# A change to a kernel

A Trainium2 kernel in raw Bass. Each change is traced through the code before it is run; then its result is given, and at the end why.

## The inputs

From the reference program:

~~~python
D_MODEL = 1024
BATCH = 1
SEQ = 256
DEPTH = 2
ROPE_THETA = 500000.0
NORM_EPS = 1e-6
QBLOCK = 128
N_BRANCH = 3
MLA_HEADS = 8
MLA_NOPE = 64
MLA_ROPE = 32
MLA_V = 64
MLA_Q_RANK = 384
MLA_KV_RANK = 256
HEAD_DIM = 64
PARTIAL_ROT_DIM = HEAD_DIM // 4
DIL_CONFIGS = ((128, 1), (512, 4), (2048, 16))
DIL_GROUPS = len(DIL_CONFIGS)
DIL_HEADS = 6
DIFF_HEADS = 4
D_FF = 2816
CONV_WIDTH = 3
GATE_COLS = N_BRANCH * D_MODEL
MLA_COLS = MLA_Q_RANK + MLA_KV_RANK + MLA_ROPE
DIL_COLS = DIL_GROUPS * 3 * DIL_HEADS * HEAD_DIM
DIFF_COLS = 3 * DIFF_HEADS * 2 * HEAD_DIM
IN_COLS = GATE_COLS + MLA_COLS + DIL_COLS + DIFF_COLS
SPLITS = [GATE_COLS, GATE_COLS + MLA_COLS, GATE_COLS + MLA_COLS + DIL_COLS]
MLA_OUT = MLA_HEADS * MLA_V
DIL_OUT = DIL_HEADS * HEAD_DIM
DIFF_OUT = DIFF_HEADS * 2 * HEAD_DIM
kernel_name = 'hybrid_mla_dilated_diff_encoder'
_drawn_inputs = setup_inputs
def setup_inputs(seed: int = 0) -> dict:
    key = jax.random.key(seed)
    ks = jax.random.split(key, 24)
    f32 = jnp.float32
    def nrm(k, shape, scale):
        return jax.random.normal(k, shape, f32) * scale
    def gain(k, n):
        return 1.0 + 0.02 * jax.random.normal(k, (DEPTH, n), f32)
    x = jax.random.normal(ks[0], (BATCH, SEQ, D_MODEL), f32)
    positions = jnp.arange(SEQ, dtype=jnp.int32)[None, :] + jax.random.randint(ks[1], (BATCH, 1), 0, 1024, dtype=jnp.int32)
    return {
        'x': x,
        'positions': positions,
        'attn_pre_norm': gain(ks[2], D_MODEL),
        'w_in': nrm(ks[3], (DEPTH, D_MODEL, IN_COLS), D_MODEL ** -0.5),
        'mla_q_norm': gain(ks[4], MLA_Q_RANK),
        'mla_w_uq': nrm(ks[5], (DEPTH, MLA_Q_RANK, MLA_HEADS * (MLA_NOPE + MLA_ROPE)), MLA_Q_RANK ** -0.5),
        'mla_kv_norm': gain(ks[6], MLA_KV_RANK),
        'mla_w_ukv': nrm(ks[7], (DEPTH, MLA_KV_RANK, MLA_HEADS * (MLA_NOPE + MLA_V)), MLA_KV_RANK ** -0.5),
        'diff_lambda': nrm(ks[8], (DEPTH, 4, HEAD_DIM), 0.1),
        'diff_subln': gain(ks[9], 2 * HEAD_DIM),
        'w_branch_mla': nrm(ks[10], (DEPTH, MLA_OUT, D_MODEL), MLA_OUT ** -0.5),
        'w_branch_dil': nrm(ks[11], (DEPTH, DIL_OUT, D_MODEL), DIL_OUT ** -0.5),
        'w_branch_diff': nrm(ks[12], (DEPTH, DIFF_OUT, D_MODEL), DIFF_OUT ** -0.5),
        'w_out': nrm(ks[13], (DEPTH, D_MODEL, D_MODEL), D_MODEL ** -0.5),
        'attn_post_norm': gain(ks[14], D_MODEL),
        'ffn_pre_norm': gain(ks[15], D_MODEL),
        'w_up': nrm(ks[16], (DEPTH, D_MODEL, 2 * D_FF), D_MODEL ** -0.5),
        'ffn_conv': nrm(ks[17], (DEPTH, CONV_WIDTH, 2 * D_FF), CONV_WIDTH ** -0.5),
        'w_down': nrm(ks[18], (DEPTH, D_FF, D_MODEL), D_FF ** -0.5),
        'ffn_post_norm': gain(ks[19], D_MODEL),
    }
def setup_inputs(seed=0):
    import zlib
    import numpy as np
    out = dict(_drawn_inputs(seed))
    spreads = {}
    factors = {'mla_q_norm': 8.0,
     'mla_kv_norm': 8.0,
     'ffn_post_norm': 3.623,
     'diff_lambda': 3.863,
     'diff_subln': 8.0}
    for name, (base, spread) in spreads.items():
        noise = np.random.default_rng([zlib.crc32(name.encode()), seed]).standard_normal(out[name].shape)
        drawn = base * np.exp(spread * noise) if base else spread * noise
        out[name] = __import__('jax').numpy.asarray(drawn.astype(out[name].dtype))
    for name, factor in factors.items():
        out[name] = (out[name] * factor).astype(out[name].dtype)
    return out
~~~

## The kernel

This version passes the check below. Parts that the changes do not touch are left out, as marked.

~~~python
from contextlib import ExitStack
import math
import numpy as np
import concourse.bass as bass
from concourse import mybir
F32 = mybir.dt.float32
F32R = mybir.dt.float32r
BF16 = mybir.dt.bfloat16
I32 = mybir.dt.int32
ALU = mybir.AluOpType
ACT = mybir.ActivationFunctionType
AX = mybir.AxisListType
P = 128
D = 1024
SEQ = 256
DEPTH = 2
NT = SEQ // P
KD = D // P
EPS = 1e-6
MLA_H, NOPE, ROPE, MLA_V = 8, 64, 32, 64
QK_M = NOPE + ROPE
# ... lines 22 to 25 left out
D_FF = 2816
# ... lines 27 to 30 left out
MLA_SCALE = float(QK_M) ** -0.5
SCALE = float(HD) ** -0.5
MASKED = -(2.0 ** 100)
# ... lines 34 to 43 stand in the diff
    for c in range(2):
        pieces += [("mla", c, k, 4, 336) for k in (0, 4)]
    pieces += [("diff", 0, k, 4, 512) for k in (0, 4)]
    pieces += [("diff", 1, 0, 4, 512), ("uq", 0, 0, 3, 384), ("diff", 1, 4, 4, 512), ("uq", 1, 0, 3, 384)]
    pieces += [("diff", 2, 0, 4, 512), ("ukv", 0, 0, 2, 512), ("diff", 2, 4, 4, 512), ("ukv", 1, 0, 2, 512)]
# ... lines 49 to 57 left out
    for u in range(NU + 1):
        if u < NU:
            pieces += [("up", 2 * u, 0, 8, 256), ("up", 2 * u + 1, 0, 8, 256)]
        if u > 0:
            pieces += [("down", u - 1, 0, 2, 1024)]
    return pieces
PIECES = plan_pieces()
NPIECE = len(PIECES)
# ... lines 66 to 72 stand in the diff
    if kind in ("uq", "ukv") or (k0 + nk == 8 and ((kind == "diff" and c < 2) or (kind == "dil" and c % 3 < 2))):
        return 2
# ... lines 75 to 78 left out
def plan_steps():
# ... lines 80 to 128 left out
    assert not waiting
    s.append(("tp", 26))
    w()
    s.append(("tp", 27))
    w()
    s.append(("pv", 10))
    while n < PIECES.index(("out", 0, 0, 4, 512)):
        w()
# ... lines 137 to 143 stand in the diff
    return s
STEPS = plan_steps()
# ... lines 146 to 152 left out
    for n, (kind, c, k0, nk, cols) in enumerate(PIECES):
# ... lines 154 to 162 left out
TILES, FIRST_TILE = plan_tiles()
NTILE = len(TILES)
assert NTILE % NB == 0
BY_DVE = ("bmla", "bdiff", "bdil", "out", "down")
GROUP_END = {}
# ... lines 168 to 172 left out
        GROUP_END[_m] = _n
NFULL = NTILE - len(GROUP_END)
def completing_piece(m):
    kind, c = TILES[m][0:2]
    return max(n for n, x in enumerate(PIECES) if x[0] == kind and (kind == "down" or x[1] == c))
DONE_ORDER = sorted(range(NTILE), key=lambda m: (completing_piece(m), m))
def full_count(m):
    return sum(1 for x in DONE_ORDER[:DONE_ORDER.index(m) + 1] if x not in GROUP_END)
def emptied(n):
    who = "dve" if TILES[n][0] in BY_DVE else "act"
    if TILES[n][0] in ("out", "down"):
# ... lines 184 to 189 stand in the diff
          if kind in ("uq", "ukv") or (kind == "diff" and c < 2) or (kind == "dil" and c % 3 < 2)]
STAGE_OF = {n: s for s, n in enumerate(STAGED)}
# ... lines 192 to 200 stand in the diff
    out, rest = [], 2 * math.pi
    for _ in range(3):
# ... lines 203 to 210 left out
def build_trunk(nc, a, out):
    with ExitStack() as ctx:
        def sb(name, shape, dt=F32, scope=ctx):
            return scope.enter_context(nc.sbuf_tensor(name, shape, dt))
        def sem(name):
            return ctx.enter_context(nc.semaphore(name))
        sb("pad_512", [P, 96])
# ... lines 218 to 226 stand in the diff
        cosT = sb("cosT", [P, NT, 16])
        sinT = sb("sinT", [P, NT, 16])
        par_all = sb("par_all", [P, DEPTH, NPAR])
# ... lines 230 to 237 left out
        roots = sb("roots", [P, 6])
        sb("pad_512_b", [P, 32])
        with ExitStack() as one:
# ... lines 241 to 244 left out
            mla_seq = sb("mla_seq", [P, NT, 704], scope=one)
# ... lines 246 to 255 left out
        with ExitStack() as two:
# ... lines 257 to 260 left out
            merged = sb("merged", [P, NT, D], scope=two)
            sb("pad_merged", [P, 256], scope=two)
            sb("pad_two", [P, NT * DIL_G * 384 + SRING * 512], scope=two)
            xn = sb("x_normed", [P, NT, D], scope=two)
# ... lines 265 to 286 left out
        bank = [ctx.enter_context(nc.psum_tensor(f"bank{i}", [P, 512], F32)) for i in range(8)]
# ... lines 288 to 300 left out
        rinv = small[:, 48:52]
        rstd_attn = small[:, 52:54]
# ... lines 303 to 309 stand in the diff
        turn_full, turn_hi, turn_emptied = sem("turn_full"), sem("turn_hi"), sem("turn_emptied")
        t_full, t_emptied = sem("t_full"), sem("t_emptied")
        score_full, max_done, exp_done, probs_ready = sem("score_full"), sem("max_done"), sem("exp_done"), sem("probs_ready")
        o_full, o_hi, o_emptied = sem("o_full"), sem("o_hi"), sem("o_emptied")
        diff_rows, diff_hi, diff_lo = sem("diff_rows"), sem("diff_hi"), sem("diff_lo")
        squares, rstd_done = sem("squares"), sem("rstd_done")
        ffn_squares, xn_done = sem("ffn_squares"), sem("xn_done")
        lat_squares, lat_normed = sem("lat_squares"), sem("lat_normed")
        attn_means, latent_means, latent_roots = sem("attn_means"), sem("latent_means"), sem("latent_roots")
        head_means, head_roots = sem("head_means"), sem("head_roots")
        means_ready, roots_ready = sem("means_ready"), sem("roots_ready")
        merged_ready = sem("merged_ready")
        post_squares, x_ready = sem("post_squares"), sem("x_ready")
        conv_mid, conv_done = sem("conv_mid"), sem("conv_done")
        gelu_done, g_ready, g_hi_done, g_lo_done = sem("gelu_done"), sem("g_ready"), sem("g_hi_done"), sem("g_lo_done")
        gain_landed = sem("gain_landed")
        x_landed = sem("x_landed")
        positions_landed, parameters_landed, par_turned = sem("positions_landed"), sem("parameters_landed"), sem("par_turned")
        attn_gain_landed = sem("attn_gain_landed")
        lambda_landed = sem("lambda_landed")
        ident_ready, distance_ready, class_ready, masks_ready = sem("ident_ready"), sem("distance_ready"), sem("class_ready"), sem("masks_ready")
# ... lines 331 to 339 left out
        def weight_source(l, kind, c, k0, nk, cols):
            if kind in ("mla", "diff", "dil", "gate"):
                c0 = {"mla": MLA0 + 336 * c, "diff": DIFF0 + 512 * c, "dil": DIL0 + 384 * c, "gate": 512 * c}[kind]
                src = a["w_in"]
            elif kind == "uq":
                src, c0 = a["mla_w_uq"], 384 * c
            elif kind == "ukv":
                src, c0 = a["mla_w_ukv"], 512 * c
            elif kind in ("bmla", "bdil", "bdiff"):
                src, c0 = a["w_branch_" + kind[1:]], 0
            elif kind == "out":
                src, c0 = a["w_out"], 512 * c
            elif kind == "up":
                src, c0 = a["w_up"], (c % 2) * D_FF + 256 * (c // 2)
            else:
# ... lines 355 to 363 stand in the diff
            return cols.rearrange("p (r j) -> p r j", r=4)
        def own_order2(cols):
            return cols.rearrange("p (c j r) -> p c r j", c=2, r=4)
        def by_class2(cols):
            return cols.rearrange("p (c r j) -> p c r j", c=2, r=4)
        def class_rows(dram):
            view = dram[0].rearrange("(j r) d -> r j d", r=4)
# ... lines 371 to 379 stand in the diff
                    s = slice(h * 512, h * 512 + 512)
                    part, t_of, dst = class_rows(out)[2 * t + r_odd]
                    eng.wait_ge(x_ready, X_START + 8 * DEPTH - 4 + 2 * t + h + 1)
                    eng.dma_start(dst[:, s], x[part, t_of, s]).then_inc(out_landed, 16)
        block = ctx.enter_context(nc.Block())
        @block.sync
        def _(sp):
            for t in range(NT):
                for h in range(2):
# ... lines 389 to 403 stand in the diff
        def _(pool):
            nc.gpsimd.memset(ident[:], 0.0)
# ... lines 406 to 432 left out
            def rope(view, heads, first, half, t):
                step = 16 // half
# ... lines 435 to 446 left out
            for l in range(DEPTH):
# ... lines 448 to 486 left out
                for j in range(6):
                    pool.wait_ge(means_ready, l * 6 + (j + 1))
                    nc.gpsimd.tensor_tensor(roots[:, j:j + 1], mean_squares[:, j:j + 1], minus_half[:], ALU.pow).then_inc(roots_ready, 1)
        @block.scalar
        def _(act):
            act.sem_inc(t_emptied, BASE)
# ... lines 493 to 501 left out
                nc.scalar.activation(cosT[:], turns[:], ACT.Sin).then_inc(tables, 1)
            def lambda_exps():
# ... lines 504 to 513 stand in the diff
                if n == 0:
                    act.wait_ge(rstd_done, l + 1)
                src = bank[n % NB]
                wait_tile(act, l, n)
                if n in STAGE_OF:
# ... lines 519 to 521 left out
                    dst = stage[:, s % SRING, :]
# ... lines 523 to 541 left out
            def empty_t(l, key):
# ... lines 543 to 546 left out
                if what == "tq":
                    kind, c, h, t = TILES[STAGED[i]]
                    rows = slice(t * P, (t + 1) * P)
                    if kind == "uq" or kind == "ukv":
                        dst = (mla_qT if kind == "uq" else mla_kT)[0:QK_M, 4 * c:4 * c + 4, rows]
                        nc.scalar.activation(dst, T_BANK[0:QK_M, :].rearrange("p (h q) -> p h q", h=4), ACT.Copy,
                                             scale=MLA_SCALE if kind == "uq" else 1.0).then_inc(t_emptied, 1)
                    elif kind == "diff":
                        dst = (diff_qT if c == 0 else diff_kT)[:, :, rows]
                        nc.scalar.activation(dst, T_BANK[:].rearrange("p (h q) -> p h q", h=4), ACT.Copy,
                                             scale=SCALE if c == 0 else 1.0).then_inc(t_emptied, 1)
                    else:
                        dst = (dil_qT if c % 3 == 0 else dil_kT)[:, :, c // 3, rows]
                        nc.scalar.activation(dst, T_BANK[:, 0:384].rearrange("p (h q) -> p h q", h=3), ACT.Copy,
                                             scale=SCALE if c % 3 == 0 else 1.0).then_inc(t_emptied, 1)
                elif what == "tp":
                    if i < 16:
                        g, qt, part = i // 2, i % 2, 0
                        freed = g - 4
                    else:
                        pair, qt, part = dil_place(i)
# ... lines 568 to 575 left out
                    else:
                        nc.scalar.activation(probsT[:, slot, :, qt * P:qt * P + P], T_BANK[:].rearrange("p (b q) -> p b q", b=4),
                                             ACT.Copy).then_inc(t_emptied, 1)
                else:
                    nc.scalar.activation(diff_o[:, i, :], T_BANK[:], ACT.Copy, scale=par_all[:, l, G_SUB:G_SUB + 1]).then_inc(t_emptied, 1)
                    act.wait_ge(t_emptied, BASE + l * NTB + (n + 1))
                    nc.scalar.activation(diff_oT[:, 0, :, i * P:i * P + P], diff_o[:, i, :].rearrange("p (h q) -> p h q", h=4),
                                         ACT.Copy).then_inc(diff_hi, 1)
            def empty_turn(l, what):
# ... lines 585 to 588 left out
                for b, (k0, nk) in enumerate(TURN_BANKS[what]):
# ... lines 590 to 592 left out
                    if what == "attn" and l == 0 and b == 3:
                        split_hi(l, 1)
                    act.wait_ge(turn_full, l * NTURN + (m + 1))
                    src = bank[4 + b]
                    if what == "merged":
# ... lines 598 to 610 stand in the diff
                act.wait_ge(x_ready, X_START + l * 8)
                for t in range(NT):
                    last = nc.scalar.activation(xn[:, t, :], x[:, t, :], ACT.Square, scale=1.0 / 32, accum_out=ss[:, 2 * t:2 * t + 1])
                last.then_inc(squares, 1)
            def post_square(l, which, t, h):
                wait_tile(act, l, post_tile(which, t, h))
                nc.scalar.activation(xn[:, t, h * 512:h * 512 + 512], bank[post_tile(which, t, h) % NB][:], ACT.Square, scale=1.0 / 32,
                                     accum_out=ss[:, 4 + 2 * t + h:5 + 2 * t + h]).then_inc(post_squares, 1)
            def pre_square(l, t):
                for h in range(2):
                    act.wait_ge(x_ready, l * 8 + (X_START + 2 * t + h + 1))
# ... lines 622 to 632 stand in the diff
                for step in STEPS:
                    what = step[0]
                    if what == "pre":
# ... lines 636 to 640 left out
                    elif what == "lambda":
                        act.dma_start(post_gain[:], a["attn_post_norm"][l, :].partition_broadcast(P)).then_inc(gain_landed, 16)
                        if l == 0:
# ... lines 644 to 659 stand in the diff
                                post_square(l, 1, t, h)
                    elif what == "latent":
# ... lines 662 to 687 left out
                    elif what == "pv":
                        g = step[1]
                        if g < 4 or g >= 8:
                            act.wait_ge(o_full, l * NPV + (g + 1))
                            if g < 4:
                                nc.scalar.activation(mla_oT[:, g, 0, :], O_BANK[:, 0:SEQ], ACT.Copy).then_inc(o_hi, 1)
                            else:
                                nc.scalar.activation(dil_oT[:, g - 8, 0, :], O_BANK[:, 0:SEQ], ACT.Copy).then_inc(o_hi, 1)
# ... lines 696 to 709 stand in the diff
                                ch = 22 * b + 2 * u + j
                                last = nc.scalar.activation(conv[:, u % 2, b, j * SEQ:(j + 1) * SEQ],
                                                            bank[4 + c % 4][:, j * SEQ:(j + 1) * SEQ], ACT.Copy,
                                                            scale=par_all[:, l, 44 + ch:45 + ch])
                            last.then_inc(conv_mid, 1)
                            if c % 2 == 1:
                                act.wait_ge(conv_done, BASE + l * 2 * NU + c)
# ... lines 717 to 723 stand in the diff
                            for m in range(f, f + tiles_of(n)):
                                empty_tile(l, m)
            store_rows(act, 1)
# ... lines 727 to 733 stand in the diff
            V.memset(table_seed[:], 0.0).then_inc(seeded, 1)
            inv = np.power(500000.0, -np.arange(0, ROPE, 2, dtype=np.float64) / ROPE).astype(np.float32)
# ... lines 736 to 738 left out
            V.tensor_copy(par_all[:, :, PRE_A:PRE_A + 8], bank[0][:, 0:16].rearrange("p (l c) -> p l c", l=DEPTH)).then_inc(par_ready, 1)
# ... lines 740 to 766 left out
            def other_classes():
# ... lines 768 to 772 left out
                V.tensor_scalar(other_class, other_class, 0.0, MASKED, ALU.is_gt, ALU.mult).then_inc(class_ready, 1)
# ... lines 774 to 785 left out
            def lambda_parameters():
                dve.wait_ge(lam_exps, 1)
                for l in range(DEPTH):
                    V.tensor_scalar(par_all[:, l, G_SUB:G_SUB + 1], par_all[:, l, G_SUB:G_SUB + 1], 1.0 - lambda_init(l), None, ALU.mult)
# ... lines 790 to 799 stand in the diff
                    if what == "attn" and l == 0 and b == 1:
                        split_lo(l, 0)
                    if what == "attn" and l == 0 and b == 3:
                        split_lo(l, 1)
                    dve.wait_ge(turn_hi, l * NTURN + (m + 1))
                    src = bank[4 + b]
                    if what == "merged":
                        last = V.scalar_tensor_tensor(out=hT_lo[:, k0:k0 + 2, :], in0=src[:].rearrange("p (k q) -> p k q", k=2), scalar=0.5,
# ... lines 808 to 821 stand in the diff
                    dve.wait_ge(t_full, l * NTB + (T_OF[("tp", 2 * p - 1)] + 1))
                    if p == 8:
# ... lines 824 to 890 left out
            def mean(key, first):
                V.tensor_scalar(mean_squares[:, ROOT[key]:ROOT[key] + 1], ss[:, first:first + 1], ss[:, first + 1:first + 2], EPS,
                                ALU.add, ALU.add).then_inc(means_ready, 1)
# ... lines 894 to 908 left out
            def empty_branch(l, n):
                kind = PIECES[n][0]
                f = first_of(n)
                for m in range(f, f + 4):
                    h, t = TILES[m][2:4]
                    s = slice(h * 512, h * 512 + 512)
                    g0 = {"bmla": 0, "bdil": D, "bdiff": 2 * D}[kind] + h * 512
# ... lines 916 to 927 left out
            for l in range(DEPTH):
                if l:
                    split_lo(l, 0)
                for step in STEPS:
# ... lines 932 to 941 left out
                    elif what == "lambda" and l == 0:
                        lambda_sums()
# ... lines 944 to 951 stand in the diff
                        for t in range(NT):
# ... lines 953 to 961 stand in the diff
                            if t == 0:
                                dve.wait_ge(gain_landed, (l * 2 + 2) * 16)
# ... lines 964 to 987 left out
                    elif what == "td":
                        t = step[1]
                        dve.wait_ge(diff_hi, l * 2 + (t + 1))
                        V.tensor_tensor(diff_oT[:, 1, :, t * P:t * P + P], diff_o[:, t, :].rearrange("p (h q) -> p h q", h=4),
                                        diff_oT[:, 0, :, t * P:t * P + P].bitcast(F32), ALU.subtract).then_inc(diff_lo, 1)
# ... lines 993 to 999 stand in the diff
                        elif kind == "out" and c == 0 and k0 == 4:
                            dve.wait_ge(gain_landed, (l * 2 + 1) * 16)
                            for t in range(NT):
                                post_gained(l, 0, t, 0)
                        elif kind == "up":
                            u, b = c // 2, c % 2
                            dve.wait_ge(conv_mid, l * 2 * NU + (c + 1))
                            for j in range(2):
                                ch = 22 * b + 2 * u + j
                                o = j * SEQ
                                cv, src = conv[:, u % 2, b, :], bank[4 + c % 4]
# ... lines 1011 to 1019 left out
                            if c % 2 == 1:
                                dve.drain()
                                dve.wait_ge(gelu_done, l * NU + (u + 1))
                                V.tensor_tensor(conv[:, u % 2, 1, :], conv[:, u % 2, 1, :], conv[:, u % 2, 0, :], ALU.mult).then_inc(g_ready, 1)
                                dve.wait_ge(g_hi_done, l * NU + (u + 1))
                                V.tensor_tensor(by_class2(g_lo[:, u % 2, :]), own_order2(conv[:, u % 2, 1, :]),
                                                by_class2(g_hi[:, u % 2, :].bitcast(F32)), ALU.subtract).then_inc(g_lo_done, 1)
# ... lines 1027 to 1033 stand in the diff
                    PE.transpose(into, ident[:], ident[:])
            keep_clock(WARM_UP, bank[7][:, 0:P])
# ... lines 1036 to 1052 left out
            def rows(hi, lo, k, t):
                return hi[:, k, t * P:(t + 1) * P], lo[:, k, t * P:(t + 1) * P]
            def lhs_of(kind, c, k, t):
# ... lines 1056 to 1065 left out
                if kind == "bdil":
                    return dil_oT[:, k, 0, t * P:(t + 1) * P], dil_oT[:, k, 1, t * P:(t + 1) * P]
# ... lines 1068 to 1080 stand in the diff
                    pe.wait_ge(hi_done, 1)
                    for kk, t in left[0:4]:
                        wait_turned(0, "mla", 0, kk)
# ... lines 1084 to 1095 stand in the diff
                    if (kk, t) == (7, 0):
                        last.then_inc(tile_full, 1)
                last.then_inc(piece_used, 1)
            def use_piece(l, n):
                if l == 0 and n < 2:
# ... lines 1101 to 1119 stand in the diff
                    last.then_inc(piece_used, 1)
                    return
                halves = 2 if cols == 1024 else 1
                width = cols // halves
# ... lines 1124 to 1130 left out
                if kind == "bmla" or kind == "bdil":
                    pe.wait_ge(o_emptied, BASE + l * NPV + (4 if kind == "bmla" else NPV))
                if kind == "bdiff":
                    pe.wait_ge(diff_lo, l * 2 + 2)
                for m in range(f, f + NT * halves):
                    h, t = TILES[m][2:4]
                    if start:
                        if m >= NB:
# ... lines 1139 to 1141 left out
                            else:
                                pe.wait_ge(tile_emptied_dve, BASE + l * N_DVE + count)
# ... lines 1144 to 1150 stand in the diff
                            if m == f:
                                wait_turned(l, kind, c, kk)
                            last = passes(bank[m % NB][:, 0:width], lhs_of(kind, c, kk, t),
                                          hi[:, k, h * 512:h * 512 + width], lo[:, k, h * 512:h * 512 + width],
                                          start and k == 0 and part == parts[0], stop and k == p_nk - 1 and part == n)
                        if m == f + NT * halves - 1:
                            last.then_inc(piece_used, 1)
                    if stop and m not in GROUP_END:
                        last.then_inc(tile_full, 1)
            def turn(l, what):
                before = TURN_BEFORE[what]
                if what == "attn":
                    pe.wait_ge(conv_done, BASE + l * 2 * NU)
                else:
                    pe.wait_ge(turn_emptied, l * NTURN + before)
# ... lines 1166 to 1168 left out
                if what == "merged":
                    pe.wait_ge(o_emptied, BASE + l * NPV + NPV)
                    pe.wait_ge(t_emptied, BASE + l * NTB + NTB)
# ... lines 1172 to 1176 left out
                for b, t in order:
                    k0, nk = banks[b]
                    h = b // 2
                    if b == 0 and what in WAITS and (l or what != "attn"):
                        keep_clock(WAITS[what][t], bank[7][:, 3 * P:4 * P])
                    if b % 2 == 0:
# ... lines 1183 to 1193 stand in the diff
                    if t == NT - 1:
# ... lines 1195 to 1200 stand in the diff
                if key == ("tq", 0):
                    pe.wait_ge(turn_emptied, l * NTURN + 7)
                return t_bank(n)
            def wait_heads(l, i):
# ... lines 1205 to 1211 left out
                pe.wait_ge(t_emptied, BASE + l * NTB + (last + 1))
            def scores(l, p):
# ... lines 1214 to 1235 left out
                else:
                    pair, qt = dil_place(2 * p)[0:2]
                    q = slice(qt * P, qt * P + P)
                    for g in range(DIL_G):
                        cols = slice(0, SEQ) if g == 0 else slice(P + g * P, 2 * P + g * P)
# ... lines 1241 to 1246 left out
            def products(l, g):
# ... lines 1248 to 1265 left out
                else:
                    pair = g - 8
# ... lines 1268 to 1280 left out
            for l in range(DEPTH):
                for step in STEPS:
                    what = step[0]
                    if what == "turn":
# ... lines 1285 to 1290 stand in the diff
                        scores(l, step[1])
                    elif what == "pv":
                        products(l, step[1])
                    elif what == "tq":
                        s = step[1]
                        T_BANK = wait_t(l, step)
# ... lines 1297 to 1306 left out
                    elif what == "tp":
                        i = step[1]
                        T_BANK = wait_t(l, step)
# ... lines 1310 to 1320 left out
ROOT = {key: j for j, key in enumerate(((0, 0), ("pre", 0), (0, 1), ("pre", 1), (1, 0), (1, 1)))}
def post_tile(which, t, h):
    return NTILE - 4 + 2 * t + h if which else NTILE - 8 + 2 * h + t
def first_of(n):
    kind, c = PIECES[n][0:2]
# ... lines 1326 to 1346 left out
~~~

## The check

Each version is built for the chip and then run in the instruction-level simulator with its race detector on. The run must end, and the outputs must be finite and agree with the reference within bounds. A version can fail by a data race, a semaphore race, a deadlock, NaN or inf, wrong values, a read of memory that it has not written, or a refusal by the build. The simulator fills memory that was never written with NaN and refuses most reads of bytes that still belong to an earlier tile.

## Change 1, to the kernel above

~~~diff
--- before.py
+++ after.py
@@ -34,10 +34,11 @@
 NB = 4
 X_START = 4
 BASE = 1
-WAITS = {"attn": (4, 14, 22), "ffn": (12, 24, 6)}
+WAITS = {"attn": (4, 14, 22)}
 WARM_UP = 12
 WARM_UP_LOAD = 14
-RING = 3
+HI_RING = 4
+LOW_RING = 5
 NU = D_FF // 256
 def plan_pieces():
     pieces = []
@@ -66,7 +67,6 @@
 OUT0 = PIECES.index(("out", 0, 0, 4, 512))
 UP0 = PIECES.index(("up", 0, 0, 8, 256))
 JOINED = [PIECES.index(("bdil", 0, 0, 2, 1024)), PIECES.index(("out", 1, 0, 4, 512))]
-assert NPIECE % RING == 0
 K_TOTAL = {"mla": 8, "diff": 8, "uq": 3, "ukv": 2, "dil": 8, "gate": 8, "bmla": 4, "bdiff": 4, "bdil": 3, "out": 8}
 def staged_by(n):
     kind, c, k0, nk, _ = PIECES[n]
@@ -137,7 +137,7 @@
     s.append(("turn", "merged"))
     for _ in range(4):
         w()
-    s += [("mid",), ("turn", "ffn")]
+    s.append(("mid",))
     while n < NPIECE:
         w()
     s.append(("end",))
@@ -184,6 +184,8 @@
         while n + 1 < NTILE and TILES[n + 1][0] == TILES[n][0]:
             n += 1
     return who, sum(1 for m in DONE_ORDER[:DONE_ORDER.index(n) + 1] if (TILES[m][0] in BY_DVE) == (who == "dve"))
+def emptied_by_dve(m):
+    return sum(1 for x in DONE_ORDER[:DONE_ORDER.index(m) + 1] if TILES[x][0] in BY_DVE)
 N_DVE = sum(1 for x in TILES if x[0] in BY_DVE)
 N_ACT = NTILE - N_DVE
 STAGED = [n for n, (kind, c, h, t) in ((n, TILES[n]) for n in DONE_ORDER)
@@ -192,9 +194,9 @@
 NSTAGE = len(STAGED)
 SRING = 4
 TURN_BANKS = {"attn": [(0, 2), (2, 2), (4, 2), (6, 2)], "merged": [(0, 2), (2, 2), (4, 2), (6, 2)],
-              "ffn": [(0, 2), (2, 2), (4, 2), (6, 2)], "latent": [(0, 2), (2, 2), (4, 1)]}
+              "latent": [(0, 2), (2, 2), (4, 1)]}
 TURN_BEFORE = {"attn": 0, "latent": 4, "merged": 7, "ffn": 11}
-NTURN = 15
+NTURN = 19
 NPAR = 3 * FT * 2 + 22 + 1
 PRE_A, PRE_F, G_Q, G_KV, G_SUB, LAM = 132, 140, 148, 151, 153, 154
 def pieces_2pi():
@@ -218,9 +220,10 @@
         x = sb("x_rows", [P, NT, D])
         hT_hi = sb("hT_hi", [P, KD, SEQ], F32R)
         hT_lo = sb("hT_lo", [P, KD, SEQ], F32R)
-        raw = sb("w_raw", [P, RING, 2048])
-        w_hi = sb("w_hi", [P, RING, 2048], F32R)
-        w_lo = sb("w_lo", [P, RING, 2048], F32R)
+        with ExitStack() as under:
+            raw = sb("w_raw", [P, LOW_RING, 2048], scope=under)
+        w_low = sb("w_low", [P, LOW_RING, 2048], F32R)
+        w_hi = sb("w_hi", [P, HI_RING, 2048], F32R)
         post_gain = sb("post_gain", [P, D])
         ident = sb("ident", [P, P])
         mask = sb("mask", [P, NT, 512], BF16)
@@ -303,7 +306,7 @@
         half_rstd = small[:, 54:56]
         distance = rope_a[:, 0:P].bitcast(I32)
         other_class = rope_b[:, 0:P]
-        raw_landed = [sem(f"raw_landed{i}") for i in range(RING)]
+        raw_landed = [sem(f"raw_landed{i}") for i in range(LOW_RING)]
         hi_done, lo_done, piece_used = sem("hi_done"), sem("lo_done"), sem("piece_used")
         tile_full, tile_emptied_act, tile_emptied_dve = sem("tile_full"), sem("tile_emptied_act"), sem("tile_emptied_dve")
         roped = sem("roped")
@@ -355,9 +358,12 @@
                 src, c0, k0 = a["w_down"], 0, 2 * c
             view = src.rearrange("l (k p) n -> l p k n", p=P)
             return view[l, :, k0:k0 + nk, c0:c0 + cols]
-        def cut(buf, n):
+        def flat(buf, l, n):
             nk, cols = PIECES[n][3:5]
-            return buf[:, n % RING, 0:nk * cols].rearrange("p (k n) -> p k n", k=nk)
+            ring = HI_RING if buf is w_hi else LOW_RING
+            return buf[:, (l * NPIECE + n) % ring, 0:nk * cols]
+        def cut(buf, l, n):
+            return flat(buf, l, n).rearrange("p (k n) -> p k n", k=PIECES[n][3])
         def own_order(cols):
             return cols.rearrange("p (j r) -> p r j", r=4)
         def by_class(cols):
@@ -371,9 +377,13 @@
             return [(slice(64 * (r % 2), 64 * (r % 2) + 64), r // 2, view[r]) for r in range(4)]
         def wait_tile(eng, l, m):
             if m in GROUP_END:
-                eng.wait_ge(piece_used, l * NPIECE + (RING + GROUP_END[m] + 1))
+                eng.wait_ge(piece_used, l * NPIECE + (HI_RING + GROUP_END[m] + 1))
             else:
                 eng.wait_ge(tile_full, l * NFULL + full_count(m))
+        def turned_bank(t, k):
+            return bank[((0, 1, 6, 7), (2, 3, 0, 1))[t][k // 2]][:, (k % 2) * P:(k % 2 + 1) * P]
+        def tile_tokens(cols, t):
+            return cols.rearrange("p (j r) -> p j r", r=4)[:, :, 2 * t:2 * t + 2]
         def store_rows(eng, r_odd):
             for t in range(NT):
                 for h in range(2):
@@ -389,15 +399,15 @@
                     sp.dma_start(x[64 * h:64 * h + 64, t, :], tokens[h, :, t, :]).then_inc(x_landed, 16)
             for l in range(DEPTH):
                 for n, piece in enumerate(PIECES):
-                    if l or n >= RING:
-                        sp.wait_ge(lo_done, l * NPIECE + (n + 1))
-                    if l == 0 and n == RING + 3:
+                    if l or n >= LOW_RING:
+                        sp.wait_ge(piece_used, l * NPIECE + (HI_RING + n + 1 - LOW_RING))
+                    if l == 0 and n == 6:
                         for gain in GAINS[1:]:
                             sp.dma_start(*gain_rows(*gain)).then_inc(parameters_landed, 16)
                         sp.dma_start(par_rows[:, 0:3 * DEPTH, :],
                                      a["ffn_conv"].rearrange("l t (c p) -> c (l t) p", p=P)).then_inc(parameters_landed, 16)
                     sp.sem_inc(slot_claimed, 1)
-                    sp.dma_start(cut(raw, n), weight_source(l, *piece)).then_inc(raw_landed[n % RING], 16)
+                    sp.dma_start(cut(raw, l, n), weight_source(l, *piece)).then_inc(raw_landed[(l * NPIECE + n) % LOW_RING], 16)
             store_rows(sp, 0)
             sp.wait_ge(out_landed, 16 * 4 * 2)
         @block.gpsimd
@@ -504,10 +514,10 @@
                 act.wait_ge(lam_sums, 1)
                 nc.scalar.activation(lam_exp[:], lam_sum[:], ACT.Exp).then_inc(lam_exps, 1)
             def split_hi(l, n):
-                nk, cols = PIECES[n][3:5]
-                act.wait_ge(raw_landed[n % RING], (l * (NPIECE // RING) + (n // RING + 1)) * 16)
+                g = l * NPIECE + n
+                act.wait_ge(raw_landed[g % LOW_RING], (g // LOW_RING + 1) * 16)
                 act.wait_ge(piece_used, l * NPIECE + (n + 1))
-                nc.scalar.activation(w_hi[:, n % RING, 0:nk * cols], raw[:, n % RING, 0:nk * cols], ACT.Copy).then_inc(hi_done, 1)
+                nc.scalar.activation(flat(w_hi, l, n), flat(raw, l, n), ACT.Copy).then_inc(hi_done, 1)
             def empty_tile(l, n):
                 kind, c, h, t = TILES[n]
                 rstd = rstd_attn[:, t:t + 1]
@@ -598,13 +608,18 @@
                         last = nc.scalar.activation(hT_hi[:, k0:k0 + 2, :], src[:].rearrange("p (k q) -> p k q", k=2), ACT.Copy, scale=0.5)
                     else:
                         dst = latT_hi if what == "latent" else hT_hi
-                        g0 = {"attn": PRE_A, "ffn": PRE_F, "latent": G_Q}[what]
+                        g0 = {"attn": PRE_A, "latent": G_Q}[what]
                         for k in range(nk):
-                            col, from_bank = dst[:, k0 + k, :], src[:, k * SEQ:(k + 1) * SEQ]
-                            if what == "ffn":
-                                col, from_bank = own_order(col), by_class(from_bank)
-                            last = nc.scalar.activation(col, from_bank, ACT.Copy,
+                            last = nc.scalar.activation(dst[:, k0 + k, :], src[:, k * SEQ:(k + 1) * SEQ], ACT.Copy,
                                                         scale=par_all[:, l, g0 + k0 + k:g0 + k0 + k + 1])
+                    last.then_inc(turn_hi, 1)
+            def ffn_hi(l, t, pairs):
+                for pair in pairs:
+                    m = TURN_BEFORE["ffn"] + 4 * t + pair
+                    act.wait_ge(turn_full, l * NTURN + (m + 1))
+                    for k in (2 * pair, 2 * pair + 1):
+                        last = nc.scalar.activation(tile_tokens(hT_hi[:, k, :], t), turned_bank(t, k).rearrange("p (h j) -> p j h", h=2), ACT.Copy,
+                                                    scale=par_all[:, l, PRE_F + k:PRE_F + k + 1])
                     last.then_inc(turn_hi, 1)
             def pre_attn(l):
                 act.wait_ge(x_landed, 16 * 4)
@@ -622,11 +637,6 @@
                     last = nc.scalar.activation(xn[:, t, h * 512:h * 512 + 512], x[:, t, h * 512:h * 512 + 512], ACT.Square, scale=1.0 / 32,
                                                 accum_out=ss[:, 2 * t + h:2 * t + h + 1])
                 last.then_inc(ffn_squares, 1)
-            def pre_scale(l, t):
-                act.wait_ge(roots_ready, l * 6 + (ROOT["pre", t] + 1))
-                for h in range(2):
-                    s = slice(h * 512, h * 512 + 512)
-                    nc.scalar.activation(xn[:, t, s], x[:, t, s], ACT.Copy, scale=roots[:, ROOT["pre", t]:ROOT["pre", t] + 1]).then_inc(xn_done, 1)
             for l in range(DEPTH):
                 if l:
                     split_hi(l, 0)
@@ -644,16 +654,14 @@
                             lambda_exps()
                     elif what == "turn":
                         empty_turn(l, step[1])
-                        if step[1] == "ffn":
-                            split_hi(l, UP0 + 1)
                     elif what == "mid":
                         post_square(l, 0, 0, 1)
                         pre_square(l, 0)
                         post_square(l, 0, 1, 1)
-                        pre_scale(l, 0)
+                        ffn_hi(l, 0, range(4))
                         pre_square(l, 1)
                         act.dma_start(post_gain[:], a["ffn_post_norm"][l, :].partition_broadcast(P)).then_inc(gain_landed, 16)
-                        pre_scale(l, 1)
+                        ffn_hi(l, 1, range(4))
                     elif what == "end":
                         for t in range(NT):
                             for h in range(2):
@@ -696,14 +704,14 @@
                     elif what == "w":
                         n = step[1]
                         kind, c, k0, nk, cols = PIECES[n]
-                        if n + 2 < NPIECE and n != UP0 - 1:
+                        if n + 2 < NPIECE:
                             split_hi(l, n + 2)
                         if kind == "out" and c == 0 and k0 == 4:
                             for t in range(NT):
                                 post_square(l, 0, t, 0)
                         if kind == "up":
                             u, b = c // 2, c % 2
-                            act.wait_ge(piece_used, l * NPIECE + (RING + n + 1))
+                            act.wait_ge(piece_used, l * NPIECE + (HI_RING + n + 1))
                             if u >= 2:
                                 act.wait_ge(g_lo_done, l * NU + (u - 1))
                             for j in range(2):
@@ -717,7 +725,7 @@
                                 nc.scalar.activation(conv[:, u % 2, 0, :], conv[:, u % 2, 0, :], ACT.Gelu_apprx_tanh).then_inc(gelu_done, 1)
                                 act.wait_ge(g_ready, l * NU + (u + 1))
                                 if u >= 2:
-                                    act.wait_ge(piece_used, l * NPIECE + (RING + PIECES.index(("down", u - 2, 0, 2, 1024)) + 1))
+                                    act.wait_ge(piece_used, l * NPIECE + (HI_RING + PIECES.index(("down", u - 2, 0, 2, 1024)) + 1))
                                 nc.scalar.activation(by_class2(g_hi[:, u % 2, :]), own_order2(conv[:, u % 2, 1, :]), ACT.Copy).then_inc(g_hi_done, 1)
                         elif kind != "down" and k0 + nk == K_TOTAL[kind] and kind not in BY_DVE:
                             f = first_of(n)
@@ -727,7 +735,6 @@
         @block.vector
         def _(dve):
             V = nc.vector
-            V.sem_inc(lo_done, RING)
             for started in (tile_emptied_dve, conv_done, o_emptied):
                 V.sem_inc(started, BASE)
             V.sem_inc(x_ready, X_START)
@@ -790,10 +797,8 @@
                     V.tensor_scalar(par_all[:, l, LAM:LAM + 1], lam_exp[:, l, 1:2], lam_exp[:, l, 0:1], -lambda_init(l), ALU.subtract, ALU.add)
                 dve.drain()
             def split_lo(l, n):
-                nk, cols = PIECES[n][3:5]
-                s = slice(0, nk * cols)
                 dve.wait_ge(hi_done, l * NPIECE + (n + 1))
-                V.tensor_tensor(w_lo[:, n % RING, s], raw[:, n % RING, s], w_hi[:, n % RING, s].bitcast(F32), ALU.subtract).then_inc(lo_done, 1)
+                V.tensor_tensor(flat(w_low, l, n), flat(raw, l, n), flat(w_hi, l, n).bitcast(F32), ALU.subtract).then_inc(lo_done, 1)
             def empty_turn(l, what):
                 for b, (k0, nk) in enumerate(TURN_BANKS[what]):
                     m = TURN_BEFORE[what] + b
@@ -808,14 +813,28 @@
                                                       in1=hT_hi[:, k0:k0 + 2, :].bitcast(F32), op0=ALU.mult, op1=ALU.subtract)
                     else:
                         hi, lo = (latT_hi, latT_lo) if what == "latent" else (hT_hi, hT_lo)
-                        g0 = {"attn": PRE_A, "ffn": PRE_F, "latent": G_Q}[what]
+                        g0 = {"attn": PRE_A, "latent": G_Q}[what]
                         for k in range(nk):
-                            lo_k, hi_k, from_bank = lo[:, k0 + k, :], hi[:, k0 + k, :].bitcast(F32), src[:, k * SEQ:(k + 1) * SEQ]
-                            if what == "ffn":
-                                lo_k, hi_k, from_bank = own_order(lo_k), own_order(hi_k), by_class(from_bank)
-                            last = V.scalar_tensor_tensor(out=lo_k, in0=from_bank, scalar=par_all[:, l, g0 + k0 + k:g0 + k0 + k + 1],
-                                                          in1=hi_k, op0=ALU.mult, op1=ALU.subtract)
+                            last = V.scalar_tensor_tensor(out=lo[:, k0 + k, :], in0=src[:, k * SEQ:(k + 1) * SEQ],
+                                                          scalar=par_all[:, l, g0 + k0 + k:g0 + k0 + k + 1],
+                                                          in1=hi[:, k0 + k, :].bitcast(F32), op0=ALU.mult, op1=ALU.subtract)
                     last.then_inc(turn_emptied, 1)
+            def ffn_lo(l, t, pairs):
+                for pair in pairs:
+                    m = TURN_BEFORE["ffn"] + 4 * t + pair
+                    dve.wait_ge(turn_hi, l * NTURN + (m + 1))
+                    for k in (2 * pair, 2 * pair + 1):
+                        last = V.scalar_tensor_tensor(out=tile_tokens(hT_lo[:, k, :], t), in0=turned_bank(t, k).rearrange("p (h j) -> p j h", h=2),
+                                                      scalar=par_all[:, l, PRE_F + k:PRE_F + k + 1],
+                                                      in1=tile_tokens(hT_hi[:, k, :], t).bitcast(F32), op0=ALU.mult, op1=ALU.subtract)
+                    last.then_inc(turn_emptied, 1)
+            def pre_scale(l, t):
+                dve.wait_ge(ffn_squares, l * NT + (t + 1))
+                mean(("pre", t), 2 * t)
+                dve.wait_ge(roots_ready, l * 6 + (ROOT["pre", t] + 1))
+                for h in range(2):
+                    s = slice(h * 512, h * 512 + 512)
+                    V.tensor_scalar(xn[:, t, s], x[:, t, s], roots[:, ROOT["pre", t]:ROOT["pre", t] + 1], None, ALU.mult).then_inc(xn_done, 1)
             def negmax_of(l, p):
                 if p >= 8:
                     dve.wait_ge(score_full, l * 28 + (2 * p + 2))
@@ -944,8 +963,6 @@
                         lambda_parameters()
                     elif what == "turn":
                         empty_turn(l, step[1])
-                        if step[1] == "ffn":
-                            split_lo(l, UP0 + 1)
                         if step[1] == "merged":
                             split_lo(l, OUT0 + 1)
                     elif what == "mid":
@@ -953,9 +970,13 @@
                             dve.wait_ge(post_squares, l * 8 + (t + 3))
                             mean((0, t), 4 + 2 * t)
                             post_gained(l, 0, t, 1)
+                            if t == 1:
+                                ffn_lo(l, 0, (0, 1))
                             post_add(l, 0, t)
-                            dve.wait_ge(ffn_squares, l * NT + (t + 1))
-                            mean(("pre", t), 2 * t)
+                            if t == 1:
+                                ffn_lo(l, 0, (2, 3))
+                            pre_scale(l, t)
+                        ffn_lo(l, 1, range(4))
                     elif what == "end":
                         for t in range(NT):
                             dve.drain()
@@ -993,7 +1014,7 @@
                     elif what == "w":
                         n = step[1]
                         kind, c, k0, nk, cols = PIECES[n]
-                        if n + 2 < NPIECE and n not in (OUT0 - 1, UP0 - 1):
+                        if n + 2 < NPIECE and n != OUT0 - 1:
                             split_lo(l, n + 2)
                         if kind in ("bmla", "bdiff", "bdil") and k0 + nk == K_TOTAL[kind]:
                             empty_branch(l, n)
@@ -1027,7 +1048,7 @@
         @block.tensor
         def _(pe):
             PE = nc.tensor
-            pe.sem_inc(piece_used, RING)
+            pe.sem_inc(piece_used, HI_RING)
             pe.wait_ge(ident_ready, 1)
             def keep_clock(steps, into):
                 for _ in range(steps):
@@ -1068,13 +1089,13 @@
                 u = c
                 return g_hi[:, u % 2, k * SEQ + t * P:k * SEQ + t * P + P], g_lo[:, u % 2, k * SEQ + t * P:k * SEQ + t * P + P]
             def wait_turned(l, kind, c, k):
-                what = {"mla": "attn", "uq": "latent", "ukv": "latent", "out": "merged", "up": "ffn"}.get(kind)
+                what = {"mla": "attn", "uq": "latent", "ukv": "latent", "out": "merged"}.get(kind)
                 if what is None or c != 0:
                     return
                 kk = k + 3 if kind == "ukv" else k
                 pe.wait_ge(turn_emptied, l * NTURN + (TURN_BEFORE[what] + kk // 2 + 1))
             def use_first(n):
-                hi, lo = cut(w_hi, n), cut(w_lo, n)
+                hi, lo = cut(w_hi, 0, n), cut(w_low, 0, n)
                 k0, cols = PIECES[n][2], PIECES[n][4]
                 left = [(k0 + k, t) for k in range(4) for t in range(NT)]
                 if n == 0:
@@ -1084,12 +1105,12 @@
                         a_hi, a_lo = rows(hT_hi, hT_lo, kk, t)
                         PE.matmul(bank[t][:, 0:cols], a_lo, hi[:, kk, :], start=kk == 0, stop=False)
                         PE.matmul(bank[t][:, 0:cols], a_hi, hi[:, kk, :], start=False, stop=False)
-                    pe.wait_ge(lo_done, 1 + RING)
+                    pe.wait_ge(lo_done, 1)
                     for kk, t in left[0:4]:
                         PE.matmul(bank[t][:, 0:cols], hT_hi[:, kk, t * P:(t + 1) * P], lo[:, kk, :], start=False, stop=False)
                     left = left[4:]
                 else:
-                    pe.wait_ge(lo_done, n + 1 + RING)
+                    pe.wait_ge(lo_done, n + 1)
                 for kk, t in left:
                     wait_turned(0, "mla", 0, kk)
                     last = passes(bank[t][:, 0:cols], rows(hT_hi, hT_lo, kk, t), hi[:, kk - k0, :], lo[:, kk - k0, :], False, kk == 7)
@@ -1101,19 +1122,17 @@
                     use_first(n)
                     return
                 kind, c, k0, nk, cols = PIECES[n]
-                if n in JOINED:
+                if n in JOINED or n in (UP0, UP0 + 1):
                     return
                 parts = [n - 1, n] if n - 1 in JOINED else [n]
-                hi, lo = cut(w_hi, n), cut(w_lo, n)
-                pe.wait_ge(lo_done, l * NPIECE + (n + 1 + RING))
+                hi, lo = cut(w_hi, l, n), cut(w_low, l, n)
+                pe.wait_ge(lo_done, l * NPIECE + (n + 1))
                 if kind == "up":
                     u, b = c // 2, c % 2
                     if c >= 4:
                         pe.wait_ge(conv_done, BASE + l * 2 * NU + (c - 3))
                     for j in range(2):
                         for k in range(8):
-                            if j == 0:
-                                wait_turned(l, kind, c, k)
                             last = passes(bank[4 + c % 4][:, j * SEQ:(j + 1) * SEQ],
                                           (hi[:, k, j * P:(j + 1) * P], lo[:, k, j * P:(j + 1) * P]),
                                           hT_hi[:, k, :], hT_lo[:, k, :], k == 0, k == 7)
@@ -1144,7 +1163,7 @@
                         else:
                             pe.wait_ge(tile_emptied_dve, BASE + l * N_DVE + 0)
                     for part in parts:
-                        hi, lo = cut(w_hi, part), cut(w_lo, part)
+                        hi, lo = cut(w_hi, l, part), cut(w_low, l, part)
                         p_k0, p_nk = PIECES[part][2:4]
                         for k in range(p_nk):
                             kk = k if kind == "down" else p_k0 + k
@@ -1183,11 +1202,9 @@
                         if what == "attn":
                             pe.wait_ge(x_landed, 16 * 4)
                             pe.wait_ge(x_ready, l * 8 + (2 * t + h + 1))
-                        elif what == "ffn":
-                            pe.wait_ge(xn_done, l * 4 + (2 * t + h + 1))
                         elif what == "merged":
                             pe.wait_ge(merged_ready, l * 4 + (2 * h + t + 1))
-                    rows = {"latent": mla_seq, "merged": merged, "attn": x, "ffn": xn}[what]
+                    rows = {"latent": mla_seq, "merged": merged, "attn": x}[what]
                     for k in range(nk):
                         last = PE.transpose(bank[4 + b][:, k * SEQ + t * P:k * SEQ + t * P + P],
                                             rows[:, t, (k0 + k) * P:(k0 + k + 1) * P], ident[:])
@@ -1195,6 +1212,40 @@
                         last.then_inc(turn_full, 1)
                 if what in WAITS and (l or what != "attn"):
                     keep_clock(WAITS[what][NT], bank[3][:, 0:P])
+            def turn_ffn(l, t):
+                pe.wait_ge(tile_emptied_dve, BASE + l * N_DVE + emptied_by_dve(post_tile(0, 1, t)))
+                for k in range(KD):
+                    if k % 4 == 0:
+                        pe.wait_ge(xn_done, l * 4 + (2 * t + k // 4 + 1))
+                    last = PE.transpose(turned_bank(t, k), xn[:, t, k * P:(k + 1) * P], ident[:])
+                    if k % 2 == 1:
+                        last.then_inc(turn_full, 1)
+            def up_tile(l, c, j, t, ks):
+                n = UP0 + c
+                hi, lo = cut(w_hi, l, n), cut(w_low, l, n)
+                pe.wait_ge(lo_done, l * NPIECE + (n + 1))
+                for k in ks:
+                    if k % 2 == 0:
+                        pe.wait_ge(turn_emptied, l * NTURN + (TURN_BEFORE["ffn"] + 4 * t + k // 2 + 1))
+                    dst = tile_tokens(bank[4 + c][:, j * SEQ:(j + 1) * SEQ], t)
+                    a_hi, a_lo = tile_tokens(hT_hi[:, k, :], t), tile_tokens(hT_lo[:, k, :], t)
+                    w_of = slice(j * P, (j + 1) * P)
+                    PE.matmul(dst, lo[:, k, w_of], a_hi, start=k == 0, stop=False, skip_group_check=True)
+                    PE.matmul(dst, hi[:, k, w_of], a_lo, start=False, stop=False, skip_group_check=True)
+                    last = PE.matmul(dst, hi[:, k, w_of], a_hi, start=False, stop=k == 7, skip_group_check=True)
+                return last
+            def first_ups(l):
+                turn_ffn(l, 0)
+                for ks in (range(0, 4), range(4, 8)):
+                    for c in range(2):
+                        up_tile(l, c, 0, 0, ks)
+                for c in range(2):
+                    up_tile(l, c, 1, 0, range(8))
+                turn_ffn(l, 1)
+                for c in range(2):
+                    for j in range(2):
+                        last = up_tile(l, c, j, 1, range(8))
+                    last.then_inc(piece_used, 1)
             def wait_t(l, key):
                 n = T_OF[key]
                 pe.wait_ge(t_emptied, BASE + l * NTB + (max(n - 1, 0) if n < N_EARLY else n))
@@ -1285,6 +1336,8 @@
                         turn(l, step[1])
                     elif what == "params" and l == 0:
                         turn_parameters()
+                    elif what == "mid":
+                        first_ups(l)
                     elif what == "w":
                         use_piece(l, step[1])
                     elif what == "score":
~~~

### Trace

1. Hunks in order.
- Constants: `RING` 3 becomes `HI_RING` 4 and `LOW_RING` 5, `NTURN` 15 becomes 19, and the "ffn" turn leaves `WAITS`, `STEPS` and `TURN_BANKS`. `emptied_by_dve` is new.
- SBUF: `raw` is allocated in scope `under` and closed, then `w_low` (same shape, F32R) and `w_hi` (4 slots) follow. There are five `raw_landed` semaphores.
- `flat`/`cut` index slots by `l * NPIECE + n`. `wait_tile` uses `HI_RING`. `turned_bank` covers banks 0,1,6,7 and 2,3,0,1. `tile_tokens` is new.
- SP: slot reuse waits on `piece_used` instead of `lo_done`.
- ACT: `split_hi` is re-indexed, `ffn_hi` is new, `pre_scale` is removed, and the `UP0 + 1` split returns to its ordinary place.
- DVE: the `lo_done` seed is removed, `split_lo` writes `w_low`, `ffn_lo` and `pre_scale` are new, and "mid" is reordered.
- PE: `piece_used` is seeded with 4, `lo_done` waits drop `RING`, and `turn_ffn`, `up_tile` and `first_ups` replace `use_piece` for UP0 and UP0+1.

2. Space. The old rings took 9 × 8 KiB = 72 KiB. `w_low` reuses the bytes of `raw` (40 KiB) and `w_hi` takes 32 KiB, which is again 72 KiB.

3. Ring counts, with g = l·NPIECE + n.
- `piece_used` = 4 + pieces used.
- `split_hi` waits for g+1, meaning piece g−4 is used. That piece is the previous owner of slot g%4.
- SP waits for g + 4 + 1 − 5 = g, meaning g−4 pieces are used, so piece g−5 is done. That piece held slot g%5. At g=5 the wait is 5, so piece 0 is used.
- PE used piece g−5 after `lo_done` g−4, so the in-place subtract has finished before the refill.
- `raw_landed[g%5]` needs (g//5+1)·16. For g=7 this is semaphore 2 at 32, and only one DMA per slot is in flight.
- `split_lo` overwrites the `raw` bytes only after `hi_done` g+1, so ACT has read them. Input and output cover identical addresses.
- The DMA writes under the name `raw` and PE reads under `w_low` after DVE has written it. How the simulator treats these aliased names is not printed.

4. Can the UP0+1 split deadlock?
- ACT issues `split_hi(UP0+1)` at step w(UP0−1) and needs pieces up to UP0−3 used.
- The DMA needs UP0−4 used.
- OUT0 = UP0−4, and the joined pair is UP0−2 and UP0−1, so neither wait reaches into the pair.
- The increment for a joined part stands in lines that are left out. Both waits are met before "mid".

5. Turn counts. "ffn" now gives 4 increments per t, and 11 + 8 = 19 = `NTURN`. `xn_done` gets 2 per t, which matches `l * 4 + (2 * t + k // 4 + 1)`. The `means_ready` order stays (0,0), (pre,0), (0,1), (pre,1), as in `ROOT`.

6. "mid" ordering.
- ACT runs post_square(0,1), pre_square 0, post_square(1,1), `ffn_hi(0)`, pre_square 1, `ffn_hi(1)`.
- `ffn_hi(0)` needs `turn_ffn(0)`, which needs DVE's `pre_scale(0)`, which needs only pre_square 0.
- DVE at t=1 waits on post_square(1,1), which stands ahead of `ffn_hi(0)` on ACT.
- `ffn_lo(0,(0,1))` and `ffn_lo(0,(2,3))` need `ffn_hi(0)`, which waits on nothing later in DVE's queue.
- pre_square 1 needs `post_add(1)`, and `pre_scale(1)` then releases `turn_ffn(1)`. No cycle forms.

7. Banks of the transposes. NTILE % 4 = 0, so the out tiles sit in bank 2h+t.
- `turn_ffn(0)` writes banks 0 and 1 (out, h=0) and 6 and 7 (merged turn, whose emptying out c=0 waited for). It waits for tile (t=0, h=1), which comes later in DVE's count than both h=0 tiles.
- `turn_ffn(1)` writes banks 2 and 3 after the wait for tile NTILE−5. It writes banks 0 and 1 after `up_tile` waited on `turn_emptied` 12 to 15.
- ACT's post_square reads come before the DVE reads through `post_squares`.
- Up piece c=2 reuses bank 6 after all turn waits.
- The body of `post_gained` is left out.

8. Is the moved `xn` write ordered? DVE writes `xn[:, t]` after `ffn_squares` t+1, and ACT's scratch writes to that t come earlier in its queue. ACT's post_square(1,1) touches only `xn[:, 1]`. The pointer scalar comes after `roots_ready`. This closes.

9. Accumulation in banks 4 and 5. Bank 4+c is 512 fp32 columns. j=0 owns columns 0–255 and j=1 owns 256–511. t=0 owns the tokens with r in {0,1}, t=1 those with r in {2,3}. Each group opens with `start=k == 0`. The Trainium skill, PSUM — Partial Sum Buffer, states that a first matmul clears the written-bits of the whole bank, on the quadrants it writes, but keeps the data. Two of these groups open at once in one bank would therefore go wrong, since all cover the same partitions: after the later `start` the earlier group's next matmul overwrites its partial sum. The question is whether any two groups overlap in one bank.

10. Issue order on bank 4 (c=0):
- (j0,t0) k0–3, then bank 5 k0–3, then (j0,t0) k4–7 with stop.
- (j1,t0) k0–7.
- After `turn_ffn(1)`, which touches banks 2, 3, 0 and 1, come (j0,t1) k0–7 and (j1,t1) k0–7.

Each start falls after the previous group in that bank has ended. Within a group the first matmul overwrites, and a strided output sets bits only on the columns it addresses. Finished sums keep their data when their bits are cleared. Matmuls complete in program order, per the same page, so the values hold. Bank 5 follows the same order.

11. Layout.
- `tile_tokens` gives [p, 64, 2] with token 4j+2t+h.
- `xn[:, t]` holds class r=2t+h in partitions 64h+j, as `class_rows` shows. The transposed column is h·64+j, and `"p (h j) -> p j h"` matches it.
- `dst` and `a_hi` share one pattern of 128 elements, with runs of two aligned fp32 values.
- `ffn_lo` takes one PSUM tensor input only.
- Whether the builder accepts a float32r moving operand and output with pairs at stride 4 is open: the Trainium skill does not say.

12. hT hazards.
- `ffn_hi(0)` overwrites `hT_hi` columns that the out matmuls read. It waits on `turn_full` from transposes issued after those matmuls.
- `ffn_hi(1)` writes elements with r in {2,3}. Its `turn_full` increments come from transposes issued after all t=0 matmuls, so those reads are finished.
- `ffn_lo(1)` follows through `turn_hi`.
- Dropping `wait_turned` for "up" is covered, because `first_ups` has waited up to `turn_emptied` 19 before c=2.

13. Banks 4 and 5, readers and earlier users.
- ACT reads bank 4 after `piece_used` for UP0, which fires on the last (j1,t1) matmul of c=0. PE then writes only bank 5.
- Earlier readers, the merged turn, were waited on by out c=0.
- The first down piece needs banks 0 to 3 free of `ffn_lo(1)`, and PE's wait on count 19 covers this.

14. Weighing. The counts, the waits and the group order all close as far as the printed lines show. The riskiest new access is the four `start` groups sharing banks 4 and 5, and it is closed by the sequential order in `first_ups`. Next is the refill of `raw` over `w_low`, closed by SP's `piece_used` wait. What stays open is how the tools handle the aliased `raw`/`w_low` names and the strided float32r matmuls. A pass is expected.

Verdict before the run: it passes the check (chance of passing: 66 in 100).

### Result

The version passed the check. It also gave the right result on a Trainium2 chip.

## Why change 1 passed

A near version failed with a data race:

~~~text
PsumBankConflict: PSUM bank conflict (core 0): Activation READ(bank0) and the earlier PE WRITE(bank0) both use PSUM bank 0, partitions 0-31, and nothing orders them: the earlier instruction is PE instruction #1654 and engine Activation is only synchronized with PE instructions through #1652.
Prior Instruction I-6274 :  PE Matmult out=[dt.float32@bank0_set+384:[[512, 128], [1, 128]]] in=[dt.float32@ident_set:[[128, 128], [1, 128]], dt.float32@x_normed_set+384:[[2048, 128], [1, 128]]] start_tensor_calc=True stop_tensor_calc=True is_transpose=True tile_size=(128, 128) tile_position=(0, 0)  update:S[turn_full]++1
[cut]
~~~

From that version to this one:

~~~diff
--- before.py
+++ after.py
@@ -382,5 +382,5 @@
                 eng.wait_ge(tile_full, l * NFULL + full_count(m))
         def turned_bank(t, k):
-            return bank[(0 if t == 0 else 6) + k // 4][:, (k % 4) * P:(k % 4 + 1) * P]
+            return bank[((0, 1, 6, 7), (2, 3, 0, 1))[t][k // 2]][:, (k % 2) * P:(k % 2 + 1) * P]
         def tile_tokens(cols, t):
             return cols.rearrange("p (j r) -> p j r", r=4)[:, :, 2 * t:2 * t + 2]
@@ -1214,6 +1214,5 @@
                     keep_clock(WAITS[what][NT], bank[3][:, 0:P])
             def turn_ffn(l, t):
-                if t == 0:
-                    pe.wait_ge(tile_emptied_dve, BASE + l * N_DVE + emptied_by_dve(post_tile(0, 1, 0)))
+                pe.wait_ge(tile_emptied_dve, BASE + l * N_DVE + emptied_by_dve(post_tile(0, 1, t)))
                 for k in range(KD):
                     if k % 4 == 0:
@@ -1240,6 +1239,7 @@
                 for ks in (range(0, 4), range(4, 8)):
                     for c in range(2):
-                        for j in range(2):
-                            up_tile(l, c, j, 0, ks)
+                        up_tile(l, c, 0, 0, ks)
+                for c in range(2):
+                    up_tile(l, c, 1, 0, range(8))
                 turn_ffn(l, 1)
                 for c in range(2):
~~~

The tightest place is the new feed-forward transpose, where PE writes PSUM while ACT and DVE empty it pair by pair. `turn_ffn` increments `turn_full` after every odd k, and `ffn_hi` reads that pair at once while PE goes on to the next.

The Trainium skill, PSUM — Partial Sum Buffer, states the deciding rule: two engines on one bank and quadrant at once collide, even at disjoint columns. The message agrees.

The near version's `bank[(0 if t == 0 else 6) + k // 4]` put four transposes, two pairs, in one bank. ACT's wait covered k = 1 (#1652), while k = 2 and k = 3 still wrote bank 0. The message names #1654, at `bank0_set+384`, which is (3 % 4) · 128, so k = 3.

The passing `bank[((0, 1, 6, 7), (2, 3, 0, 1))[t][k // 2]]` gives each pair its own bank. The increment sits on the last write to that bank, so the wait in `ffn_hi` covers every PE write there. DVE's read follows ACT's through `turn_hi`. Banks 0 and 1 are rewritten at t = 1 only after `up_tile` has waited for `turn_emptied` 12 and 13.

The trace in hindsight. Steps 7 and 10 carried the forecast, but only in part: step 7 tested earlier users of each transpose bank and never asked whether ACT reads a bank that PE is still writing. That is the risk the near version hit, and `k // 2` closes it; step 14 ranked other accesses as riskiest. The following two sentences of the trace are false, though neither changes a conclusion. Step 7 misread the argument order of `post_tile(which, t, h)`: for t = 0 the call `post_tile(0, 1, t)` names tile (t=1, h=0), which is NTILE−7 and the later of the two h=0 tiles, not tile (t=0, h=1); banks 0 and 1 are still covered. Step 4 calls the increment for a joined part left out, but `if m == f + NT * halves - 1:` with `last.then_inc(piece_used, 1)` is printed inside the loop over `parts`, so each part gets one. Step 7 also rested on the left-out body of `post_gained`. The pass, with the right result on the chip, settles both doubts of step 14: the aliased `raw`/`w_low` names and the strided float32r matmuls.

To carry over. When a change makes PE signal after part of its writes so that ACT or DVE can start emptying PSUM, map each signalled group to its bank and quadrant and check that no later PE write lands in one already released to a reader before PE is ordered after that reader; disjoint columns of one bank and quadrant do not keep them apart.
